# A change to a kernel

A Trainium2 kernel in Tile. Each change is traced through the code before it is run; then its result is given, and at the end why.

## The inputs

From the reference program:

~~~python
D_MODEL = 1024
BATCH = 1
SEQ = 512
DEPTH = 2
GRID_W = 64
CTX_LEN = 256
HEAD_DIM = 64
D_MIX = D_MODEL
RWKV_WIDTH = D_MIX // 4
RWKV_HEADS = RWKV_WIDTH // HEAD_DIM
RWKV_LORA_W = 64
RWKV_LORA_A = 64
RWKV_LORA_G = 128
RWKV_IN = 3 * RWKV_WIDTH + RWKV_LORA_W + RWKV_LORA_A + RWKV_LORA_G
RWKV_SPLITS = (RWKV_WIDTH, 2 * RWKV_WIDTH, 3 * RWKV_WIDTH, 3 * RWKV_WIDTH + RWKV_LORA_W, 3 * RWKV_WIDTH + RWKV_LORA_W + RWKV_LORA_A)
CONV_W = 3
GN_EPS = 64e-5
S5_WIDTH = D_MIX // 4
S5_CH = 16
S5_GROUPS = S5_WIDTH // S5_CH
S5_STATE = 64
ATT_WIDTH = D_MIX - RWKV_WIDTH - S5_WIDTH
ATT_HEADS = ATT_WIDTH // HEAD_DIM
ATT_KV_HEADS = 2
ATT_GQ = ATT_HEADS // ATT_KV_HEADS
WINDOW = 128
ATT_BLOCK = 128
ROPE_BASE = 10000.0
IN_SPLITS = (RWKV_IN, RWKV_IN + S5_WIDTH, RWKV_IN + S5_WIDTH + ATT_WIDTH, RWKV_IN + S5_WIDTH + ATT_WIDTH + ATT_KV_HEADS * HEAD_DIM)
D_IN = IN_SPLITS[-1] + ATT_KV_HEADS * HEAD_DIM
N_GROUPS = 4
EXPERTS_PER_GROUP = 8
TOP_K_EXPERT = 2
N_MOD = 6
~~~

## The kernel

This version passes the check below. Parts that the changes do not touch are left out, as marked.

~~~python
import itertools
import math
from contextlib import ExitStack
import numpy as np
import concourse.bass as bass
import concourse.tile as tile
from concourse import mybir
from concourse.masks import make_identity
F32 = mybir.dt.float32
BF = mybir.dt.bfloat16
I32 = mybir.dt.int32
F32R = mybir.dt.float32r
AF = mybir.ActivationFunctionType
ALU = mybir.AluOpType
AX = mybir.AxisListType
PSUM = bass.MemoryType.PSUM
ET = mybir.EngineType
D = 1024
CT, LT = 256, 512
T = CT + LT
# ... lines 21 to 36 left out
    def bank(self):
        return self.ps.tile([128, 512], F32, name='b_' + self.stream[0], tag='b_' + self.stream[0], bufs=self.stream[1])
# ... lines 39 to 64 left out
def mod_c(k):
# ... lines 66 to 77 left out
    nc.vector.tensor_reduce(k.sel, pm.rearrange("p g s -> p s g"), axis=AX.X, op=ALU.add)
    k.cols = []
    for l in range(2):
        bc = k.cp.tile([128, 16], F32, name='bmc%d' % l)
        nc.scalar.dma_start(bc, k.a['b_mod'][l, 0:2048].rearrange("(j p) -> p j", p=128))
        k.cols.append((k.cp.tile([128, 2, 8, 2], F32, name='cols%d' % l), bc))
def mod_unit(k, l, mp, c0, n, bufs=2):
# ... lines 85 to 97 left out
    nc.scalar.copy(r, p)
# ... lines 99 to 112 left out
def x_turn(k, xr, i, x):
    for h in range(2):
# ... lines 115 to 117 left out
        (k.nc.vector.tensor_copy if h else k.nc.scalar.copy)(xr[:, 4 * h:4 * h + 4, 128 * i:128 * i + 128], p.rearrange("p (k t) -> p k t", k=4))
def x_split(k, l, xT, xr, kk):
    nc = k.nc
    cols = k.cols[l][0]
    for q, c in ((1, slice(0, CT)), (0, slice(CT, T))):
        if kk % 4 == 3:
            nc.vector.tensor_scalar(xr[:, kk, c], xr[:, kk, c], cols[:, 1, kk, q:q + 1], cols[:, 0, kk, q:q + 1], op0=ALU.mult, op1=ALU.add)
        else:
            nc.scalar.activation(xr[:, kk, c], xr[:, kk, c], AF.Identity, bias=cols[:, 0, kk, q:q + 1], scale=cols[:, 1, kk, q:q + 1])
    (nc.scalar.copy if kk % 4 == 3 else nc.vector.tensor_copy)(xT[0][:, kk], xr[:, kk])
    (nc.gpsimd if kk % 2 else nc.vector).tensor_tensor(xT[1][:, kk], xr[:, kk], xT[0][:, kk].bitcast(F32), op=ALU.subtract)
def ln_rows(k, l):
    gb = k.cp.tile([128, 2, 8], F32, name='lnc')
    for j, n in enumerate(('ln2_g', 'ln2_b')):
# ... lines 132 to 134 left out
    V = k.nc.vector
# ... lines 136 to 142 left out
def x_tile(k, l, P, xT, i, x, cols):
    nc = k.nc
    q = 1 if i < 2 else 0
    c = slice(128 * i, 128 * i + 128)
# ... lines 147 to 149 left out
    def rest():
        ts = [P.tile([128, 4, 128], F32, name='xm', bufs=2) for _ in ps]
        for kk in range(8):
# ... lines 153 to 155 left out
            else:
                nc.scalar.activation(t, p, AF.Identity, bias=cols[:, 0, kk, q:q + 1], scale=cols[:, 1, kk, q:q + 1])
        for h, t in enumerate(ts):
            g = slice(4 * h, 4 * h + 4)
            nc.scalar.copy(xT[0][:, g, c], t)
            nc.gpsimd.tensor_tensor(xT[1][:, g, c], t, xT[0][:, g, c].bitcast(F32), op=ALU.subtract)
    return rest
def win(k, l, pp, at, load=False):
    nc = k.nc
    if (l, at) not in k.win:
# ... lines 166 to 169 left out
    if len(w) == 1 and not load:
        r = w[0]
        w[:] = [pp.tile([128, 8, 256], F32R, name='win%d' % q, bufs=2) for q in range(2)]
        nc.scalar.copy(w[0], r)
        (nc.gpsimd if at in (1, 3) else nc.vector).tensor_tensor(w[1], r, w[0].bitcast(F32), op=ALU.subtract)
    return w
def proj(k, l, pp, xT, sink, tiles, segs=SEGS):
    nc = k.nc
    skip = () if l == 0 else (0, 1, 7, 10, 11, 12, 13)
    for m in tiles:
        wt = win(k, l, pp, m // 2)
        j = m % 2
        for c0, n in segs:
# ... lines 183 to 185 left out
            for kk in range(8):
                for q, (u, v) in enumerate(((0, 0), (0, 1), (1, 0))):
# ... lines 188 to 191 left out
def rwkv_consts(k):
    nc, c = k.nc, k.cp
    k.cum, k.msk = [], []
    for d in range(2):
# ... lines 196 to 200 left out
        k.cum.append(m)
        s = c.tile([128, 2, 64], F32, name='msk%d' % d)
        st = ALU.is_gt if d == 0 else ALU.is_lt
        for h in range(2):
            r = slice(64 * h, 64 * h + 64)
            nc.vector.tensor_scalar(s[r, 0, :], k.jp[r, r], 0.0, None, op0=st)
            nc.vector.tensor_scalar(s[r, 1, :], k.jp[r, r], 0.0, None, op0=op)
        k.msk.append(s)
# ... lines 209 to 216 left out
def rwkv_weights(k, l, rp, fp):
    nc, a = k.nc, k.a
    wa = fp.tile([128, 2, 2, 256], F32, name='wa2')
    for j, n in enumerate(('w2', 'a2')):
        r, z = slice(64 * j, 64 * j + 64), slice(64 - 64 * j, 128 - 64 * j)
# ... lines 222 to 240 left out
def conv_sink(k, P, cv, cvd, m, c0, p, n):
    nc = k.nc
    o = P.tile([128, 512], F32, name='cvs', bufs=2)
    nc.scalar.activation(o[:, :n], p[:, :n], AF.Copy, scale=cv[:, m, 1:2])
# ... lines 245 to 250 left out
def rwkv(k, l, st, cvd, Y, ys, streams, fill):
    nc, tc = k.nc, k.tc
    emit_ctx = l == 0
    P = k.pool('rwA', st)
    sS, sF = ExitStack(), ExitStack()
    Q = k.pool('rwS', sS, side='right')
    Fp = k.pool('rwF', sF)
    Rp = None
    pb, wa, g2 = rwkv_weights(k, l, P, Fp)
    V, G, A = nc.vector, nc.gpsimd, nc.scalar
    rec = k.dram('rec%d' % l, [12, 2, 128, 1024])
    sca = k.dram('sca%d' % l, [12, 8, 128, 64])
    atd = k.dram('atd%d' % l, [12, 128, 2, 256])
    def sigmoid(t):
        A.activation(t, t, AF.Tanh, scale=0.5)
        V.tensor_scalar(t, t, 0.5, 0.5, op0=ALU.mult, op1=ALU.add)
    GM, VT, GL = {}, {}, {}
    SB = 3
    FS, GS = streams
    bon, Ytm = {}, {}
    inv_o = k.dram('inv_out', [96, 64, 64])
    inv_t = k.dram('inv_t', [96, 32, 32])
    batches = (((0, 1, 2), (1, 0, 5)), ((3, 4, 5), (4, 3, 2)))
# ... lines 274 to 284 stand in the diff
        Cv = Fp.tile([128, 8, 128], F32, name='cvt', bufs=3)
        m0, m1 = (0, 8) if out else (2, 7)
        k.load = nc.sync.dma_start(Cv[:, m0:m1, :], cvd[i, :, m0:m1, :])
        A.activation(Cv[0:64, 6, :], Cv[0:64, 6, :], AF.Tanh)
        if out:
            GL[i] = P.tile([128, 128], F32, name='gl%d' % i)
            A.activation(GL[i], Cv[:, 7, :], AF.Tanh, scale=0.5)
            V.tensor_scalar(GL[i], GL[i], 0.5, 0.5, op0=ALU.mult, op1=ALU.add)
        p = k.bank()
        nc.tensor.matmul(p, Cv[:, 6, :], wa[:, 0].rearrange("r d n -> r (d n)"), start=True, stop=True)
        sg = Fp.tile([128, 512], F32, name='sg', bufs=2)
        V.tensor_tensor(sg, p, pb['w0'], op=ALU.add)
        sigmoid(sg)
        p = k.bank()
        nc.tensor.matmul(p, Cv[:, 6, :], wa[:, 1].rearrange("r d n -> r (d n)"), start=True, stop=True)
        av = Fp.tile([128, 2, 256], F32, name='av', bufs=3)
        V.tensor_tensor(av.rearrange("p d n -> p (d n)"), p, pb['a0'], op=ALU.add)
        sigmoid(av)
        rk = Fp.tile([128, 512], F32, name='rk', bufs=2)
# ... lines 304 to 306 left out
        o = slice(128 * m0, 512)
        A.copy(rk[:, o], p[:, o])
# ... lines 309 to 313 left out
        A.copy(VT[i], p[:, 0:256])
        kk = Fp.tile([128, 256], F32, name='kk', bufs=2)
        sq = Fp.tile([128, 256], F32, name='sq', bufs=1)
        G.tensor_tensor(kk, kt, pb['k_k'], op=ALU.mult)
        G.tensor_tensor(sq, kk, kk, op=ALU.mult)
        ss = Fp.tile([128, 4], F32, name='ss', bufs=2)
        V.tensor_reduce(ss, sq.rearrange("p (h n) -> p h n", h=4), axis=AX.X, op=ALU.add)
# ... lines 321 to 332 left out
        A.activation(gc, pg[:, 0:8], AF.Exp)
# ... lines 334 to 336 left out
        kd = Fp.tile([128, 2, 256], F32, name='kd', bufs=3)
# ... lines 338 to 340 left out
        at = Fp.tile([128, 2, 256], F32, name='e1', bufs=3)
        e2 = Fp.tile([128, 2, 256], F32, name='e2')
        V.scalar_tensor_tensor(at, sg.rearrange("p (d n) -> p d n", d=2), EM05, cm, op0=ALU.mult, op1=ALU.add)
        A.activation(at, at, AF.Exp)
        A.activation(e2, cm, AF.Exp, scale=-1.0)
        rh = None
        if out:
            rh = Fp.tile([128, 2, 256], F32, name='e3', bufs=3)
            A.activation(rh, cm, AF.Exp)
        V.tensor_tensor(at, at, kk[:, None, :].to_broadcast([128, 2, 256]), op=ALU.mult)
        if out:
            ks = Fp.tile([128, 256], F32, name='ks', tag='sq', bufs=1)
# ... lines 353 to 356 left out
            V.tensor_reduce(bon[i], ks.rearrange("p (h n) -> p h n", h=4), axis=AX.X, op=ALU.add)
            V.tensor_tensor(rh, rh, r[:, None, :].to_broadcast([128, 2, 256]), op=ALU.mult)
        kh, bt = kd, av
        V.tensor_tensor(kh, kd, e2, op=ALU.mult)
        G.tensor_tensor(bt, av, e2, op=ALU.mult)
# ... lines 362 to 368 left out
    def back(i):
        out = emit_ctx or i >= 2
        k.stream = GS
        at, rh, bt, kh = F.pop(i)
        n = 2 if out else 1
        j = len(done) % 2
        done.append(i)
        vv = vz[j]
        nc.scalar.dma_start(vv[0:64], rec[slot[i, 0], :, 0:64, 256:512].rearrange("c t x -> t c x"))
        for d in range(2):
            z = slot[i, d]
            ar = Fp.tile([128, 2, 2, 2, 64], F32, name='ar', bufs=2)
            p = k.bank()
            for s, src in ((0, at), (1, rh))[0:n]:
                for q in range(2):
                    tr(k, p[:, 256 * s + q * 128:256 * s + q * 128 + 128], src[:, d, q * 128:q * 128 + 128])
                A.copy(ar[:, s].rearrange("p c q t -> p q c t"), p[:, 256 * s:256 * s + 256].rearrange("p (q c t) -> p q c t", q=2, c=2))
            if out:
                nc.scalar.dma_start(rec[z, :, :, 640:768].rearrange("c p x -> p c x"), ar[:, 1].rearrange("p c q t -> p c (q t)"))
            bk = bz[(2 * j + d) % 2]
            p = k.bank()
# ... lines 390 to 409 stand in the diff
            p = k.bank()
            for h in range(4):
                q, hp = divmod(h, 2)
                for cp in range(2):
                    nc.tensor.matmul(p[64 * cp:64 * cp + 64, 64 * h:64 * h + 64], sc[:, 0, cp, hp, q, :], vv[:, cp, 64 * h:64 * h + 64], start=True, stop=True)
            r1 = Fp.tile([128, 256], F32, name='r1', bufs=2)
            A.copy(r1, p[:, 0:256])
            nc.scalar.dma_start(atd[z, :, 1], r1)
    def dblk(ap, s0, q):
        return bass.AP(tensor=ap.tensor, offset=ap.offset + s0 * 4096 + 2080 * q, ap=[[4096, 24], [64, 32], [1, 32]])
    def inverse(b):
        R = 4
        Bm = Q.tile([112, 32, 32], F32, name='Bm')
        tm = Q.tile([112, 32, 32], F32, name='itm')
        Xl = Q.tile([112, R, 32], F32, name='Xl')
        Xh = Q.tile([112, 32 - R, 32], F32, name='Xh')
# ... lines 426 to 448 left out
        for q in range(2):
            f, v = slice(24 * q, 24 * q + 24), slice(64 + 24 * q, 88 + 24 * q)
# ... lines 451 to 456 left out
    def solve(i, d):
# ... lines 458 to 463 left out
        at = Q.tile([128, 2, 256], F32, name='atl', bufs=SB)
        nc.scalar.dma_start(at, atd[z])
        x = Q.tile([128, 4, 64], F32, name='x', bufs=SB)
        for cp in range(2):
# ... lines 468 to 472 left out
        for cp in range(2):
# ... lines 474 to 477 left out
            A.copy(w[v:v + 32], p[v:v + 32, 0:128].rearrange("p (h t) -> p h t", h=4))
        p = k.bank()
        for cp in range(2):
# ... lines 481 to 485 left out
        own = [slice(0, 64), slice(64, 128)]
# ... lines 487 to 489 left out
        for cp in range(2):
            p = k.bank()
            for hq, h in heads:
                hp, q = divmod(hq, 2)
                nc.tensor.matmul(p[64 * hp:64 * hp + 64, 64 * q:64 * q + 64], at[own[cp], 0, 64 * h:64 * h + 64], x[own[cp], hq, :], start=True, stop=True)
            for hq, h in heads:
                nc.tensor.matmul(p[64:128, 256 + 64 * h:320 + 64 * h], x[own[cp], hq, :], at[own[cp], 1, 64 * h:64 * h + 64], start=True, stop=True)
            A.activation(xa[:, cp], p[:, 0:128], AF.Copy, scale=-1.0)
# ... lines 498 to 501 left out
    S = [None, None]
    seen = set()
    def step(n, d):
        c = chain[d][n]
        i, cp = divmod(c, 2)
        lo = slice(64, 128)
        emit = emit_ctx or i >= 2
        S0 = S[d]
        R = Rp.tile([128, 1024], F32, name='rec%d' % d, bufs=3)
# ... lines 511 to 521 left out
        if n < 11:
            k.stream = (FS, GS)[d]
            p3 = k.bank()
            for h in (0, 2, 1, 3) if d else (1, 3, 0, 2):
                q, hp = divmod(h, 2)
                nc.tensor.matmul(p3[64 * hp:64 * hp + 64, 64 * q:64 * q + 64], kb[:, 64 * h:64 * h + 64], vu[:, 64 * h:64 * h + 64],
# ... lines 528 to 531 left out
            pv = p3[:, 0:128].rearrange("p (q v) -> p q v", q=2)
            if n:
                V.tensor_tensor(t, pv, S0[1], op=ALU.add)
            else:
                V.tensor_copy(t, pv)
# ... lines 537 to 544 left out
        if emit:
            late.append((n, d, i, cp, R, S0))
    late = []
    def output(n, d, i, cp, R, S0):
        own = slice(64 * cp, 64 * cp + 64)
        vu, rf = R[:, 256:512], R[:, 640:768]
        sc = R[:, 768:1024].rearrange("p (h t) -> p h t", h=4)
        k.stream = (FS, GS)[d]
        p4 = k.bank()
        if n:
            for q in range(2):
                nc.tensor.matmul(p4[own, 128 * q:128 * q + 128], rf[:, 64 * q:64 * q + 64], S0[0][:, q].rearrange("p h v -> p (h v)"),
                                 start=q == 0, stop=False, skip_group_check=True)
        for h in range(4):
            q, hp = divmod(h, 2)
            nc.tensor.matmul(p4[own, 64 * h:64 * h + 64], sc[:, 2 * hp + q, :], vu[:, 64 * h:64 * h + 64],
                             start=not n and h == 0, stop=True, skip_group_check=True)
# ... lines 562 to 564 left out
        if (i, cp) in seen:
            V.tensor_tensor(y[own], p4[own, 0:256], y[own], op=ALU.add)
        else:
            A.copy(y[own], p4[own, 0:256])
            seen.add((i, cp))
    def finish(tiles):
# ... lines 571 to 575 left out
        for j, i in enumerate(tiles):
            y = Ytm[i]
            V.tensor_reduce(mv[:, j], h4(y), axis=AX.X, op=ALU.add)
            V.tensor_scalar(mv[:, j], mv[:, j], 1.0 / 64, None, op0=ALU.mult)
            V.tensor_tensor(h4(y), h4(y), mv[:, j, :, None].to_broadcast([128, 4, 64]), op=ALU.subtract)
            s2 = Rp.tile([128, 256], F32, name='sq', bufs=1)
            G.tensor_tensor(s2, y, y, op=ALU.mult)
            V.tensor_reduce(vv[:, j], h4(s2), axis=AX.X, op=ALU.add)
# ... lines 584 to 586 left out
        for j, i in enumerate(tiles):
# ... lines 588 to 591 left out
            s2 = Rp.tile([128, 256], F32, name='sq', bufs=1)
            V.tensor_tensor(h4(s2), h4(VT[i]), bon[i][:, :, None].to_broadcast([128, 4, 64]), op=ALU.mult)
            G.tensor_tensor(y, y, s2, op=ALU.add)
# ... lines 595 to 601 left out
            A.copy(ys[i], p[:, 0:256].rearrange("p (m t) -> p m t", m=2))
    groups = {3: (0, 1), 9: (3, 4), 11: (2, 5)}
    def outputs(n):
        while late:
# ... lines 606 to 608 left out
    def steps(ns):
        for n in ns:
# ... lines 611 to 613 left out
            while live:
# ... lines 615 to 624 left out
    for j, i in enumerate(ahead):
# ... lines 626 to 656 left out
def rope_tables():
# ... lines 658 to 660 left out
    ang = np.concatenate([(pos // 64).astype(f)[:, None] * inv, (pos % 64).astype(f)[:, None] * inv], axis=1)
    c, s = np.cos(ang).T, np.sin(ang).T
    return np.stack([np.concatenate([c, c, c, c]), np.concatenate([-s, s, -s, s])]).astype(f)
def attn_consts(k):
# ... lines 665 to 668 left out
    for n, op in (('bl', ALU.is_lt), ('br', ALU.is_gt)):
        m = c.tile([128, 128], BF, name=n)
        nc.vector.tensor_scalar(m, k.jp, 0.0, -1e30, op0=op, op1=ALU.mult)
        k.band.append(m)
def attention(k, l, P, qd, kvd, yd, done):
    nc = k.nc
    V, A, G = nc.vector, nc.scalar, nc.gpsimd
    emit_ctx = l == 0
    sink = P.tile([128, 8], F32, name='sink')
    nc.sync.dma_start(sink, row(k.a['attn_sink'][l]).to_broadcast([128, 8]))
    vt = P.tile([128, 6, 128], F32, name='vta')
    for q in range(0, 6, 3):
        vT = P.tile([128, 384], F32, name='vT', tag='qr', bufs=1)
        nc.sync.dma_start(vT, kvd[:, 1, 128 * q:128 * q + 384])
        p = k.bank()
        for j in range(3):
            tr(k, p[:, 128 * j:128 * j + 128], vT[:, j * 128:j * 128 + 128])
        A.copy(vt[:, q:q + 3, :], p[:, 0:384].rearrange("p (j t) -> p j t", j=3))
    def rope(xs, turned, i, n):
        rp = P.tile([128, 2, 128], F32, name='rope', bufs=1)
        nc.sync.dma_start(rp, k.a['rope'][:, :, 128 * i:128 * i + 128].rearrange("s p t -> p s t"))
        G.tensor_tensor(turned, turned, rp[:, 1:2, :].to_broadcast([128, n, 128]), op=ALU.mult)
# ... lines 691 to 701 stand in the diff
        for h in range(2):
# ... lines 703 to 709 stand in the diff
        if q >= 2:
            qr = P.tile([128, 4, 128], F32, name='qr', tag='qr', bufs=1)
            for h in range(2):
                for b in range(2):
                    r = 64 * h + 32 * b
                    nc.sync.dma_start(qr[r:r + 32], qd[q, 64 * h + 32 - 32 * b:64 * h + 64 - 32 * b])
            rope([(slice(0, 128), qb)], qr, q - 2, 4)
        return qb
    def scores(u):
        qb, keys, e, v = u['qb'], u['keys'], u['e'], u['v']
        nk = len(keys)
        w = min(128 * nk, 512)
# ... lines 722 to 737 stand in the diff
                    nc.tensor.matmul(aa[r][:, 128 * c:128 * c + 128], k.idb, k.band[m], start=False, stop=True, skip_group_check=True)
            V.tensor_reduce(mx[:, 0, r:r + 1], aa[r][:, 0:w], axis=AX.X, op=ALU.max)
        sm = P.tile([128, 4, 2], F32, name='sm', bufs=3)
        src = mx[:, 0]
        if b is not None:
            V.tensor_reduce(mx[:, 1], b[:, 0:256].rearrange("p (r t) -> p r t", r=2), axis=AX.X, op=ALU.max)
            V.tensor_tensor(mx[:, 0], mx[:, 0], mx[:, 1], op=ALU.max)
        sk = sink[:, 4 * v + 2 * e:4 * v + 2 * e + 2]
        V.scalar_tensor_tensor(sm[:, 0], src, 0.125, sk, op0=ALU.mult, op1=ALU.max)
        V.tensor_scalar(sm[:, 1], sm[:, 0], -1.0, None, op0=ALU.mult)
        G.tensor_tensor(sm[:, 3], sk, sm[:, 0], op=ALU.subtract)
        A.activation(sm[:, 3], sm[:, 3], AF.Exp)
        s2 = P.tile([128, 2, 2], F32, name='s2', bufs=3)
        pr = P.tile([128, 2, 640], F32, name='pr', bufs=2)
        for r in range(2):
            A.activation(pr[:, r, 0:w], aa[r][:, 0:w], AF.Exp, bias=sm[:, 1, r:r + 1], scale=0.125, accum_out=s2[:, 0, r:r + 1])
            if b is not None:
                A.activation(pr[:, r, 512:640], b[:, 128 * r:128 * r + 128], AF.Exp, bias=sm[:, 1, r:r + 1], scale=0.125, accum_out=s2[:, 1, r:r + 1])
        G.tensor_tensor(sm[:, 2], sm[:, 3], s2[:, 0], op=ALU.add)
        if b is not None:
            G.tensor_tensor(sm[:, 2], sm[:, 2], s2[:, 1], op=ALU.add)
        V.reciprocal(sm[:, 2], sm[:, 2])
        for r in range(2):
            V.tensor_scalar(pr[:, r, 0:128 * nk], pr[:, r, 0:128 * nk], sm[:, 2, r:r + 1], None, op0=ALU.mult)
        u['pr'] = pr
    PT = {}
    def turn(u):
        pr, nk = u['pr'], len(u['keys'])
        for c0 in range(0, nk, 2):
            p = k.bank()
            n = min(2, nk - c0)
            for c in range(n):
                for r in range(2):
                    tr(k, p[:, 256 * c + 128 * r:256 * c + 128 * r + 128], pr[:, r, 128 * (c0 + c):128 * (c0 + c) + 128])
            t = P.tile([128, 512], F32, name='pt', bufs=6)
            (A.copy if c0 % 4 else V.tensor_copy)(t[:, 0:256 * n], p[:, 0:256 * n])
            PT[u['v'], c0 // 2] = t
    def values(u):
        q, keys, e = u['q'], u['keys'], u['e']
        nk = len(keys)
# ... lines 778 to 781 left out
        for c in range(nk):
            for v in range(2):
                nc.tensor.matmul(o[64 * v:64 * v + 64, 0:256], vt[:, keys[c][0], 64 * v:64 * v + 64],
                                 PT[v, c // 2][:, 256 * (c % 2):256 * (c % 2) + 256], start=c == 0, stop=c == nk - 1)
        A.copy(ob[:, 256 * e:256 * e + 256], o[:, 0:256])
# ... lines 787 to 789 left out
    tiles = [(q, [(0, None), (1, None)]) for q in range(2)] if emit_ctx else []
    for i in range(4):
        keys = [(0, None), (1, None)]
        if i > 0:
            keys.append((i + 1, 0))
        if i < 3:
            keys.append((i + 3, 1))
        keys.append((i + 2, None))
        tiles.append((2 + i, keys))
    prev = None
    for q, keys in tiles:
        qb, ob = query(q), {}
        for e in range(2):
            for v in range(2):
                u = dict(q=q, keys=keys, e=e, v=v, qb=qb, ob=ob)
# ... lines 805 to 815 left out
    V = k.nc.vector
# ... lines 817 to 820 left out
    V.tensor_scalar(t, r, 1.4426950408889634, MAGIC, op0=ALU.mult, op1=ALU.add)
# ... lines 822 to 824 left out
    V.tensor_scalar(t, t, 127.0, 8388608.0, op0=ALU.add, op1=ALU.mult)
# ... lines 826 to 828 left out
    V.tensor_scalar(p, r, cs[7], cs[6], op0=ALU.mult, op1=ALU.add)
    for j in range(5, -1, -1):
        V.tensor_tensor(p, p, r, op=ALU.mult)
        V.tensor_scalar(p, p, cs[j], None, op0=ALU.add)
    V.tensor_tensor(out, p, i.bitcast(F32), op=ALU.mult)
# ... lines 834 to 840 left out
def s5_params(k, P, Z):
    nc, a = k.nc, k.a
    V, A, G = nc.vector, nc.scalar, nc.gpsimd
    N = 64
    pk = Z.tile([128, 44, N], F32, name='s_pk')
    ar, ai, ais, rc, rs, m8, cr, cs = pk[:, 0:9], pk[:, 9:18], pk[:, 18:27], pk[:, 27:34], pk[:, 34:41], pk[:, 41], pk[:, 42], pk[:, 43]
# ... lines 847 to 850 left out
    for n in ('re', 'im'):
# ... lines 852 to 857 left out
        A.copy(z[n], p[:, 0:N])
    def new(n, w=N):
        return P.tile([128, w], F32, name=n)
    def mul(o, x, y):
        V.tensor_tensor(o, x, y, op=ALU.mult)
# ... lines 863 to 866 left out
    V.tensor_scalar(q, r, 0.15915494309189535, MAGIC, op0=ALU.mult, op1=ALU.add)
    V.tensor_scalar(q, q, -MAGIC, None, op0=ALU.add)
    for c in (-6.28125, -1.9340515136718750e-3, -1.2556659146741148e-6):
        V.scalar_tensor_tensor(r, q, c, r, op0=ALU.mult, op1=ALU.add)
# ... lines 871 to 873 left out
    A.activation(ph[:, 0], r, AF.Sin, scale=0.5)
    mul(ph[:, 0], ph[:, 0], ph[:, 0])
    V.tensor_scalar(ph[:, 0], ph[:, 0], -2.0, 1.0, op0=ALU.mult, op1=ALU.add)
    V.memset(ar[:, 0], 1.0)
    V.memset(ai[:, 0], 0.0)
    mul(ar[:, 1], mag, ph[:, 0])
# ... lines 880 to 883 left out
        V.tensor_tensor(o_r, o_r, t, op=ALU.subtract)
        mul(o_i, x_r, y_i)
        mul(t, x_i, y_r)
        V.tensor_tensor(o_i, o_i, t, op=ALU.add)
    t4 = P.tile([128, 4, N], F32, name='s_t4')
    for n in (1, 2, 4):
        b = [128, n, N]
        cmul(ar[:, n + 1:2 * n + 1], ai[:, n + 1:2 * n + 1], ar[:, 1:n + 1], ai[:, 1:n + 1],
             ar[:, n:n + 1].to_broadcast(b), ai[:, n:n + 1].to_broadcast(b), t4[:, 0:n])
# ... lines 893 to 907 left out
    V.tensor_tensor(den, den, t, op=ALU.add)
    V.reciprocal(den, den)
    nr = new('s_nr')
    V.tensor_scalar(nr, ar[:, 1], -1.0, None, op0=ALU.add)
    mul(cr, nr, z['re'])
    mul(t, ai[:, 1], z['im'])
    V.tensor_tensor(cr, cr, t, op=ALU.add)
# ... lines 915 to 917 left out
    V.tensor_tensor(ci, ci, t, op=ALU.subtract)
# ... lines 919 to 929 left out
def s5_bc(k, l, P):
    nc, a = k.nc, k.a
    V, A = nc.vector, nc.scalar
    B = []
    for n in range(2):
# ... lines 935 to 937 left out
        B.append(t)
    C = []
    for n in range(2):
# ... lines 941 to 947 left out
        A.copy(u.rearrange("p g c -> p (g c)"), p[:, 0:256])
        C.append(u)
# ... lines 950 to 952 left out
def s5_z(pk, B, C):
    return dict(ar=pk[:, 0:9], ai=pk[:, 9:18], ais=pk[:, 18:27], rc=pk[:, 27:34], rs=pk[:, 34:41], m8=pk[:, 41], cr=pk[:, 42], cs=pk[:, 43], B=B, C=C)
def s5_tables(k, l, d, qt, z, P, Kc):
    nc = k.nc
    V, A, G = nc.vector, nc.scalar, nc.gpsimd
    gd = slice(16 * d + 4 * qt, 16 * d + 4 * qt + 4)
    gh = slice(4 * qt, 4 * qt + 4)
# ... lines 960 to 966 left out
        V.tensor_tensor(bb[n], bb[n], t, op=ALU.add if n == 0 else ALU.subtract)
# ... lines 968 to 974 left out
    order = (lambda x: rev(pw(x, 0, 8))) if d == 0 else (lambda x: pw(x, 0, 8))
    V.tensor_tensor(ep, order(z['ar'])[:, :, :, None].to_broadcast(s4), bb[0][:, :, None, :].to_broadcast(s4), op=ALU.mult)
    V.tensor_tensor(tp, order(z['ais'])[:, :, :, None].to_broadcast(s4), bb[1][:, :, None, :].to_broadcast(s4), op=ALU.mult)
    G.tensor_tensor(ep, ep, tp, op=ALU.add)
# ... lines 979 to 982 left out
    A.copy(em[0], p.rearrange("p (g x) -> p g x", g=4))
    pv = p.rearrange("p (g h x) -> p g h x", g=4, h=2)
    for h in range(2):
        V.tensor_copy(em[1][:, :, 64 * h:64 * h + 64], pv[:, :, 1 - h, :])
# ... lines 987 to 992 left out
    V.tensor_tensor(l1, pw(z['ar'], 0, 9)[:, :, :, None].to_broadcast(s9), c1[:, :, None, :].to_broadcast(s9), op=ALU.mult)
    V.tensor_tensor(t9, pw(z['ai'], 0, 9)[:, :, :, None].to_broadcast(s9), c2[:, :, None, :].to_broadcast(s9), op=ALU.mult)
    G.tensor_tensor(l1, l1, t9, op=ALU.add)
# ... lines 996 to 1002 left out
    pv = p[0:16].rearrange("p (g x) -> p g x", g=4)
    mid, far = (pv[:, :, 0:16], pv[:, :, 16:128]) if d == 0 else (pv[:, :, 112:128], pv[:, :, 0:112])
    V.tensor_tensor(Kc[:, :, 112:128], Kc[:, :, 112:128], mid, op=ALU.add)
    A.copy(Kc[:, :, 128:240] if d == 0 else Kc[:, :, 0:112], far)
    return w
def s5_turns(k, qt, z, P):
    V, G = k.nc.vector, k.nc.gpsimd
    C = P.tile([128, 2, 4, 96], F32, name='s_C', bufs=1)
    S = P.tile([128, 2, 4, 96], F32, name='s_S', bufs=1)
# ... lines 1012 to 1015 left out
    while n < 96:
# ... lines 1017 to 1024 left out
        V.tensor_tensor(t1, t1, x, op=ALU.subtract)
        G.tensor_tensor(t2, S[:, :, :, 0:e], pc, op=ALU.mult)
        G.tensor_tensor(y, C[:, :, :, 0:e], pS, op=ALU.mult)
        G.tensor_tensor(t2, t2, y, op=ALU.add)
# ... lines 1029 to 1031 left out
def s5(k, l, P, pk, BC, uF, yd):
    nc, a = k.nc, k.a
    V, A, G = nc.vector, nc.scalar, nc.gpsimd
# ... lines 1035 to 1042 left out
    zT = P.tile([128, 2, T], F32, name='s_zT')
# ... lines 1044 to 1057 left out
    for n, (qt, d) in enumerate(turn):
# ... lines 1059 to 1073 left out
        for g in range(4):
            p = py[0:96, 128 * g:128 * g + 128]
            for q, (lhs, tab) in enumerate(zip(E, (w['l1'][:, g, 1:9, :], w['l2'][:, g]))):
                nc.tensor.matmul(p, lhs[:, g, :], tab if d == 0 else tab[:, ::-1, :], start=d == 0 and q == 0 and g == 0, stop=False, skip_group_check=True)
        if d == 1:
            for g in range(4):
                nc.tensor.matmul(py[0:96, 128 * g:128 * g + 128], u[:, g, :], M[:, g, :], start=False, stop=True, skip_group_check=True)
            A.activation(zt[:, :, 4 * (qt % 2):4 * (qt % 2) + 4, :], py[0:96, :].rearrange("p (g t c) -> p t g c", g=4, t=8), AF.Gelu_apprx_tanh)
        yield 'r'
        if d == 1 and qt % 2:
            for t0 in (0, 4):
# ... lines 1085 to 1087 left out
                A.copy(zT[:, qt // 2, :].rearrange("p (j t) -> p t j", t=8)[:, t0:t0 + 4, :], p[:, 0:384].rearrange("p (t j) -> p t j", t=4))
            yield 'o'
    for m in range(2):
        for c0, n in SEGS[0 if emit_ctx else 1:]:
# ... lines 1092 to 1095 left out
            A.activation(sg[:, :n], p[:, :n], AF.Sigmoid, bias=gb[:, m:m + 1])
# ... lines 1097 to 1099 left out
def s5_chunks(k, P, u):
    A = k.nc.scalar
    ut = P.tile([96, 8, 8, 16], F32, name='s_ut', bufs=1)
    for s0 in (0, 4):
# ... lines 1104 to 1106 left out
        A.copy(ut[:, :, s0:s0 + 4, :], p[0:96, :].rearrange("p (s g c) -> p g s c", s=4, g=8))
    uT = P.tile([128, 8, 96], F32, name='s_uT', bufs=2)
    for q in range(2):
# ... lines 1110 to 1112 left out
        A.copy(uT[:, 4 * q:4 * q + 4, :], p[:, 0:384].rearrange("p (g j) -> p g j", g=4))
    return uT
def s5_scan(k, d, qt, z, P, w, uT):
    nc = k.nc
    V, G = nc.vector, nc.gpsimd
    E = P.tile([128, 4, 96], F32, name='s_E', bufs=2)
    E2 = P.tile([128, 4, 96], F32, name='s_E2', bufs=2)
    segs = ((0, slice(0, 96)),) if d == 0 else ((0, slice(31, None, -1)), (32, slice(95, 31, -1)))
    for n, dst in ((0, E), (1, E2)):
# ... lines 1122 to 1124 left out
        pv = p[:, 0:384].rearrange("p (g j) -> p g j", g=4)
        tab = w['C'] if n == 0 else w['S']
        for m0, js in segs:
            src = pv[:, :, js]
            m = slice(m0, m0 + src.shape[2])
            V.tensor_tensor(dst[:, :, m], src, tab[:, :, m], op=ALU.mult)
    G.tensor_tensor(E, E, E2, op=ALU.add)
# ... lines 1132 to 1136 left out
    for dst, tab, eng in ((GC, w['C'], V), (GS, w['S'], G)):
        if d == 0:
            V.memset(dst[:, :, 0], 0.0)
            eng.tensor_tensor(dst[:, :, 1:96], E2[:, :, 0:95], tab[:, :, 0:95], op=ALU.mult)
        else:
            V.memset(dst[:, :, 31], 0.0)
            eng.tensor_tensor(dst[:, :, 30::-1], E2[:, :, 0:31], tab[:, :, 0:31], op=ALU.mult)
            eng.tensor_tensor(dst[:, :, 95:31:-1], E2[:, :, 31:95], tab[:, :, 31:95], op=ALU.mult)
    return GC, GS
def brow(k, P, name, src, n=D, bufs=1):
# ... lines 1147 to 1149 left out
class Route:
    def __init__(self, k, l, P, NT):
        nc, a, self.k, self.l, self.P, self.W = k.nc, k.a, k, l, P, k.cp
# ... lines 1153 to 1164 left out
    def new(self, n, s, dt=F32, bufs=2):
        return self.P.tile(s, dt, name='r_' + n, bufs=bufs)
    def logits(self, j, hT):
# ... lines 1168 to 1173 left out
        nc.scalar.copy(lt, p[:, 0:128])
# ... lines 1175 to 1178 left out
    def choose(self, ts):
        k, nc, new, L = self.k, self.k.nc, self.new, self.L
        V = nc.vector
        def along(x, sh):
            return x[:, :, None].to_broadcast(sh)
        def first(out, val, n, rev):
# ... lines 1185 to 1187 left out
            V.tensor_reduce(m, t, axis=AX.X, op=ALU.max)
# ... lines 1189 to 1192 left out
        V.tensor_reduce(gm, g, axis=AX.X, op=ALU.max)
        V.tensor_tensor(gd, g, along(gm, s4), op=ALU.subtract)
        nc.scalar.activation(ge, gd, AF.Exp)
# ... lines 1196 to 1199 left out
        V.tensor_reduce(e8, sel.rearrange("p t g j -> p t j g"), axis=AX.X, op=ALU.add)
        V.tensor_reduce(m1, e8, axis=AX.X, op=ALU.max)
        V.tensor_tensor(e8, e8, along(m1, s8), op=ALU.subtract)
# ... lines 1203 to 1205 left out
        V.tensor_reduce(d, e8b, axis=AX.X, op=ALU.max)
        V.tensor_tensor(e8b, e8b, along(d, s8), op=ALU.subtract)
# ... lines 1208 to 1212 left out
        A = new('A', [128, 2, 32], BF)
        V.tensor_tensor(A, Ef[:, 0], Ef[:, 1], op=ALU.add)
        V.tensor_reduce(gs, ge, axis=AX.X, op=ALU.add)
        nc.scalar.activation(d, d, AF.Exp)
        V.scalar_tensor_tensor(den, d, 1.0, gs, op0=ALU.add, op1=ALU.mult)
# ... lines 1218 to 1220 left out
        def rank():
# ... lines 1222 to 1230 left out
            V.tensor_reduce(pf, tm, axis=AX.X, op=ALU.add)
# ... lines 1232 to 1235 left out
            for j, t in enumerate(ts):
                for i in range(2):
                    s = nc.gpsimd.indirect_dma_start(out=self.tab, out_offset=bass.IndirectOffsetOnAxis(ap=pos[:, i, j:j + 1], axis=0),
                                                     in_=k.tokd[:, t, i, :], in_offset=None)
                    for r in self.scat:
                        k.tc.declare_no_dep(s.ins, r.ins, reason="every token and choice has a row of its own")
                    self.scat.append(s)
        return rank
    def finish(self):
        k, nc, W = self.k, self.k.nc, self.W
        V = nc.vector
# ... lines 1247 to 1251 left out
        V.tensor_tensor(cnt, self.base, k.eb, op=ALU.subtract)
        V.tensor_tensor(tv, cnt[:, :, None].to_broadcast([128, 32, 11]), k.thr[:, None, :].to_broadcast([128, 32, 11]), op=ALU.is_gt)
        V.tensor_reduce(nf, tv, axis=AX.X, op=ALU.add)
# ... lines 1255 to 1258 left out
        V.tensor_reduce(np2, nf.rearrange("p (j h) -> p j h", h=2), axis=AX.X, op=ALU.max)
# ... lines 1260 to 1270 left out
        pi, pv = p[:, 0:16 * NB].rearrange("p (b j) -> p b j", j=16), p[:, 16 * NB:48 * NB].rearrange("p (b e) -> p b e", e=32)
# ... lines 1272 to 1275 left out
        for o in range(NB):
            tr(k, pv[:, o, :], tf[:, o].rearrange("e h s -> e (h s)"))
        dx = W.tile([128, NB, 32], I32, name='dx')
        V.tensor_copy(dx, pv)
# ... lines 1280 to 1282 left out
        while s < 32:
# ... lines 1284 to 1288 left out
        G = nc.gpsimd
        V.tensor_tensor(lv, ce[:, None, :].to_broadcast([128, 24, 32]), k.cnt[:, :, None].to_broadcast([128, 24, 32]), op=ALU.is_le)
        V.tensor_reduce(li[:, 0], lv, axis=AX.X, op=ALU.add)
        V.tensor_tensor(lv, lv, ce[:, None, :].to_broadcast([128, 24, 32]), op=ALU.mult)
        V.tensor_reduce(li[:, 1], lv, axis=AX.X, op=ALU.max)
# ... lines 1294 to 1302 left out
def mixing(k, l, sO, sR, before, yd, ys, x_src, x1, hd, NTOK):
    nc, a = k.nc, k.a
    V, G, A = nc.vector, nc.gpsimd, nc.scalar
# ... lines 1306 to 1321 left out
    def part(i):
# ... lines 1323 to 1335 left out
        for h in range(2):
            c = slice(512 * h, 512 * h + 512)
# ... lines 1338 to 1343 left out
    for _ in range(2):
        ready.append(parts.pop(0))
# ... lines 1346 to 1348 left out
    P = k.pool('mix', sR, side='right')
    R = k.pool('route', sR, side='right')
# ... lines 1351 to 1365 left out
    def norm(i):
# ... lines 1367 to 1382 left out
        for h in range(2):
            c = slice(512 * h, 512 * h + 512)
# ... lines 1385 to 1391 left out
        r = slice(128 * (i - t0), 128 * (i - t0) + 128)
# ... lines 1393 to 1395 left out
        for q in range(2):
# ... lines 1397 to 1399 left out
            (A.copy if q else V.tensor_copy)(hT[:, 4 * q:4 * q + 4, :], p.rearrange("p (k t) -> p k t", k=4))
        def affine():
            V.tensor_scalar(sb[:, 1:2], mv[:, 0:1], sb[:, 0:1], -1.0, op0=ALU.mult, op1=ALU.mult)
            A.activation(t, t, AF.Identity, bias=sb[:, 1:2], scale=sb[:, 0:1])
# ... lines 1404 to 1409 left out
    while groups:
        g = groups[0]
        if all(i in ys and i in ready for i in g):
            groups.pop(0)
            for j, i in enumerate(g):
                hT, late = norm(i)
                while pend:
                    pend.pop(0)()
                rt.logits(j, hT)
                (pend if groups else rt.late).append(late)
# ... lines 1420 to 1424 left out
        else:
            if parts:
                ready.append(parts.pop(0))
                part(ready[-1])
            while pend:
# ... lines 1430 to 1432 left out
    while pend:
# ... lines 1434 to 1436 left out
NB = 3
# ... lines 1438 to 1462 left out
def tokens_T(k, M, xg):
# ... lines 1464 to 1467 left out
    for q in range(2):
        p = k.bank()
        pv = p.rearrange("p (k t) -> p k t", k=4)
        for kk in range(4):
            tr(k, pv[:, kk, 0:n], xv[:, 4 * q + kk, :])
        (nc.scalar.copy if q else nc.vector.tensor_copy)(xT[:, 4 * q:4 * q + 4, :], pv[:, :, 0:n])
    return xT
def ffn_up(k, M, xT, wg, wu, more=''):
# ... lines 1476 to 1485 left out
def ffn_down(k, M, a, wd, dst, yb, gate, more=''):
# ... lines 1487 to 1491 left out
    cp = nc.vector.tensor_copy(aT, pa[:, 0:256].rearrange("p (j x) -> p j x", j=2))
    py = k.bank()
    for q in range(4):
        h, j = divmod(q, 2)
        for s in range(2):
            mm = nc.tensor.matmul(py[64 * s:64 * s + 64, :], aT[:, j, 64 * h:64 * h + 64], wd[:, q, 512 * s:512 * s + 512], start=q == 0, stop=q == 3)
    y = M.tile([128, 512], F32, name='y' + more, bufs=2 if more else 3)
    ev = nc.scalar.copy(y, py) if gate is None else nc.vector.tensor_tensor(y, py, gate, op=ALU.mult)
    sc = nc.gpsimd.indirect_dma_start(out=yb, out_offset=bass.IndirectOffsetOnAxis(ap=dst, axis=0), in_=y, in_offset=None,
                                      bounds_check=3071, oob_is_err=False)
    k.tc.declare_no_dep(sc.ins, group=yb.tensor.name, reason="rows of another choice")
    k.tc.add_to_no_dep_group(yb.tensor.name, sc.ins)
    return mm, cp, ev, sc
class Weights:
    def __init__(self, k, l, *pools):
        a = k.a
        self.k, self.tiles, self.n, self.ws, self.after = k, [], 0, {}, None
        for P in pools:
            self.add(P, (0, 1, 2))
        self.src = [(a['expert_w_gate'][l], {'k': 8}, FE), (a['expert_w_up'][l], {'k': 8}, FE), (a['expert_w_down'][l], {'p': 128}, D)]
    def add(self, P, order):
        for j in range(3):
            P.tile([128, 4096], F32, name='w%d' % j)
        self.tiles += [(P, j) for j in order]
    def tile(self):
        P, j = self.tiles[self.n % len(self.tiles)]
        self.n += 1
        return P.tile([128, 4096], F32, name='w%d' % j)
    def fetch(self, e, j):
# ... lines 1521 to 1524 left out
        if self.after is not None:
            self.k.tc.add_manual_dep(f.ins, self.after.ins.name, mybir.DependencyInfo(mybir.DependencyClass.Sync, mybir.DependencyReason.DATA),
                                     reason="the first expert's tokens go first")
            self.after = None
        return v
    def get(self, e):
        w = self.ws.setdefault(e, [])
        while len(w) < 3:
            w.append(self.fetch(e, len(w)))
        return w
AHEAD = 3
def token_rows(k, M):
    xg = [M.tile([128, D], F32, name='xg%d' % q) for q in range(AHEAD)]
    xo = [M.tile([128, D], F32, name='xo%d' % q) for q in range(3)]
    for j, x in enumerate(xg + xo):
        (k.nc.gpsimd if j % 2 else k.nc.vector).memset(x, 0.0)
    return xg, xo
def gathers(k, rt, wts, hd, NTOK, xg, xo):
    nc, tc = k.nc, k.tc
    def gather(out, idx):
        return nc.gpsimd.indirect_dma_start(out=out, out_offset=None, in_=hd, in_offset=bass.IndirectOffsetOnAxis(ap=idx, axis=0),
# ... lines 1546 to 1557 left out
    with tc.issue_after(gs[-1].ins):
        for j, b in ((0, 1), (0, 2), (1, 1)):
            others(j, b)
    wts.after = gs[0]
    return gather, first, more, others
def experts(k, l, M, wts, rt, yb, xg, xo, gather, first, more, others):
# ... lines 1564 to 1571 left out
    for e in range(NE + 1):
# ... lines 1573 to 1583 left out
        with ExitStack() as late:
            for x in ffn_down(k, M, act.pop(c), w[2], rt.dx[:, 0, c:c + 1], yb, gate):
                late.enter_context(tc.issue_after(x.ins))
# ... lines 1587 to 1610 left out
def combine(k, l, P, w, yb, x1, put):
    nc, a = k.nc, k.a
    V, G, A = nc.vector, nc.gpsimd, nc.scalar
# ... lines 1614 to 1625 left out
    for i in range(t0, 6):
        t = i - t0
        uvx[i] = [P.tile([128, D], F32, name='c' + n, bufs=6) for n in 'uvx']
        for y, r in zip(uvx[i], (yf[t * 128:t * 128 + 128, :], yf[768 + t * 128:768 + t * 128 + 128, :], x1[t * 128:t * 128 + 128])):
            nc.sync.dma_start(y, r)
        if t == 1 and l == 0:
            gts.append(rows(mr[0, 3]))
        elif t == 1:
            gb = rows(a['ln2_g'][l]), rows(a['ln2_b'][l])
    def scale(i):
        A.activation(uvx[i][0], uvx[i][0], AF.Copy, scale=w[:, 0, i - t0:i - t0 + 1])
# ... lines 1637 to 1642 left out
    def moments(i):
# ... lines 1644 to 1647 left out
        V.scalar_tensor_tensor(u, x, ALPHA, u, op0=ALU.mult, op1=ALU.add)
# ... lines 1649 to 1653 left out
        uvx[i].append(sb)
    rest = {}
    def norm(i):
        u, v, x, sb = uvx[i]
        A.activation(u, u, AF.Identity, bias=sb[:, 1:2], scale=sb[:, 0:1])
# ... lines 1659 to 1662 left out
    for i in range(t0, 11):
        for j, f in ((1, outputs), (4, follow), (2, moments), (3, norm), (0, scale)):
# ... lines 1665 to 1671 left out
def s5_sink(k, uF):
    def sink(m, c0, p, n):
        k.nc.scalar.copy(uF[:, m - 8, c0:c0 + n], p[:, :n])
    return sink
def input_side(k, l, W, pk, BC, xT, uF):
    nc = k.nc
    dr = {n: k.dram(n + str(l), s) for n, s in (('cvd', [6, 128, 8, 128]), ('qd', [6, 128, 4, 128]), ('kvd', [128, 2, T]), ('yd', [6, 128, 8, 128]))}
    with ExitStack() as st:
        S = k.pool('s5', st)
        cv = conv_weights(k, l, S)
        def sink(m, c0, p, n):
# ... lines 1683 to 1686 left out
            nc.scalar.copy(o[:, :n], p[:, :n])
            if m < 14:
                to_tiles(k, dr['qd'], m - 10, c0, n, o, nc.scalar)
            else:
                nc.gpsimd.dma_start(dr['kvd'][:, m - 14, c0:c0 + n], o[:, :n])
        with k.tc.manual_schedule(engines={ET.PE}):
            if uF is None:
                uF = S.tile([128, 2, T], F32, name='uF')
# ... lines 1695 to 1699 left out
            for n, step in enumerate(s5(k, l, S, pk, BC, uF, dr['yd'])):
# ... lines 1701 to 1708 left out
                for _ in itertools.islice(tiles, u[j % len(u)]):
# ... lines 1710 to 1714 left out
def trunk(tc, a, out):
    k = K(tc, a)
    nc = k.nc
    with ExitStack() as st:
        k.cp = k.pool('c', st)
# ... lines 1720 to 1728 left out
        x2 = k.dram('x2', [T, D])
        gb = ln_rows(k, 0)
        sX, sZ = ExitStack(), ExitStack()
        X = k.pool('xt', sX, side='right')
        xT = [X.tile([128, 8, T], F32R, name='xT%d' % q) for q in range(2)]
# ... lines 1734 to 1736 left out
        with ExitStack() as s1:
# ... lines 1738 to 1741 left out
            xr = z.tile([128, 8, T], F32, name='xr')
            with ExitStack() as s2:
                mp = k.pool('mod', s2)
                k.stream = ('x', 3)
                pk = s5_params(k, k.pool('s5t', s2), Z)
# ... lines 1747 to 1764 left out
        for l in range(2):
            NTOK = T if l == 0 else LT
# ... lines 1767 to 1777 left out
            with ExitStack() as s1:
# ... lines 1779 to 1781 left out
                att = attention(k, l, k.pool('att', sA, side='right'), dr['qd'], dr['kvd'], dr['yd'], done)
                def before(i=None):
                    for _ in iter(lambda: i in done or next(att, True), True):
# ... lines 1785 to 1789 left out
                def fill(at):
# ... lines 1791 to 1794 left out
                    with tc.issue_after(k.load.ins):
                        for _ in itertools.islice(att, n):
# ... lines 1797 to 1799 left out
                    for _ in itertools.islice(mixes, x):
# ... lines 1801 to 1804 left out
                while not k.rest:
                    next(mixes)
            with ExitStack() as s1:
# ... lines 1808 to 1812 left out
                while not k.normed:
                    next(mixes)
                with tc.issue_after(k.store.ins):
                    wts.get(1)
                *_, rt = mixes
# ... lines 1818 to 1822 left out
                with ExitStack() as s2:
                    psum(s2)
                    k.stream = ('m', 8)
                    wts.add(k.pool('wc', s2, side='right'), (1, 2, 0))
                    experts(k, l, k.pool('moe', s2), wts, rt, yb, *rows, *gs)
            if l == 0:
                sX = ExitStack()
                X = k.pool('xt', sX, side='right')
                xT = [X.tile([128, 8, T], F32R, name='xT%d' % q) for q in range(2)]
                W = k.pool('win', sX, side='right')
                uF = W.tile([128, 2, T], F32, name='uF')
            with ExitStack() as s1:
# ... lines 1835 to 1837 left out
                def put(i, n, g, b):
# ... lines 1839 to 1843 left out
                    if l == 0:
# ... lines 1845 to 1847 left out
                        def more():
                            rest()
                            if i % 2:
                                for m in (8, 9):
                                    todo[m % 2 if i < 5 else 0].append(lambda m=m: list(proj(k, 1, W, xT, lambda *x: todo[1].append(lambda: s5_sink(k, uF)(*x)), (m,), ((128 * i - 128, 256),))))
# ... lines 1853 to 1865 left out
def kernel(**inputs):
# ... lines 1867 to 1870 left out
    for name in _INS + ['rope']:
        a = rope_tables() if name == 'rope' else np.ascontiguousarray(inputs[name])
# ... lines 1873 to 1879 left out
~~~

## The check

Each version is built for the chip and then run in the instruction-level simulator with its race detector on. The run must end, and the outputs must be finite and agree with the reference within bounds. A version can fail by a data race, a semaphore race, a deadlock, NaN or inf, wrong values, a read of memory that it has not written, or a refusal by the build. The simulator fills memory that was never written with NaN and refuses most reads of bytes that still belong to an earlier tile. Tile gives a tile its slot at its first write; tiles of one tag take their slots in the order in which the code first writes them, while other ready work may be reordered; a deadlock over slots is found when the kernel is built.

## Change 1, to the kernel above

~~~diff
--- before.py
+++ after.py
@@ -274,11 +274,9 @@
     slot = {(i, d): 6 * b + 3 * d + j for b in range(2) for d in range(2) for j, i in enumerate(batches[b][d])}
     F, done = {}, []
     vz = [Fp.tile([128, 2, 256], F32, name='vz%d' % j) for j in range(2)]
-    bz = [Fp.tile([128, 2, 2, 2, 2, 64], F32, name='bz%d' % j) for j in range(2)]
+    bz = [Fp.tile([128, 2, 2, 2, 64], F32, name='bz%d' % j) for j in range(2)]
     for j in range(2):
         G.memset(vz[j][64:128], 0.0)
-        for hp in range(2):
-            G.memset(bz[j][64 - 64 * hp:128 - 64 * hp, hp], 0.0)
     def front(i):
         out = emit_ctx or i >= 2
         k.stream = FS
@@ -390,20 +388,18 @@
             for s, src in ((0, bt), (1, kh)):
                 for q in range(2):
                     tr(k, p[:, 256 * s + q * 128:256 * s + q * 128 + 128], src[:, d, q * 128:q * 128 + 128])
-                pv = p[:, 256 * s:256 * s + 256].rearrange("p (q c t) -> p q c t", q=2, c=2)
-                for hp in range(2):
-                    r_ = slice(64 * hp, 64 * hp + 64)
-                    A.copy(bk[r_, hp, :, :, 1 - s, :], pv[r_])
+                A.copy(bk[:, :, :, 1 - s, :], p[:, 256 * s:256 * s + 256].rearrange("p (q c t) -> p q c t", q=2, c=2))
             sc = Fp.tile([128, 2, 2, 2, 2, 64], F32, name='sc', bufs=2)
+            pvs = [k.bank().rearrange("p (c q s t) -> p c q s t", c=2, q=2, s=2) for _ in range(2)]
+            for q in range(2):
+                for cp in range(2):
+                    for hp in range(2):
+                        r_ = slice(64 * hp, 64 * hp + 64)
+                        nc.tensor.matmul(pvs[hp][:, cp, q, 0:n, :], bk[r_, q, cp].rearrange("p s t -> p (s t)"),
+                                         ar[r_, 0:n, cp, q, :], start=True, stop=True)
             for hp in range(2):
-                p = k.bank()
-                pv = p.rearrange("p (c q s t) -> p c q s t", c=2, q=2, s=2)
-                for q in range(2):
-                    for cp in range(2):
-                        nc.tensor.matmul(pv[:, cp, q, 0:n, :], bk[:, hp, q, cp].rearrange("p s t -> p (s t)"),
-                                         ar[:, 0:n, cp, q, :], start=True, stop=True)
                 for s in range(n):
-                    V.tensor_tensor(sc[:, s, :, hp], pv[:, :, :, s, :], k.msk[d][:, None, s:s + 1, :].to_broadcast([128, 2, 2, 64]), op=ALU.mult)
+                    V.tensor_tensor(sc[:, s, :, hp], pvs[hp][:, :, :, s, :], k.msk[d][:, None, s:s + 1, :].to_broadcast([128, 2, 2, 64]), op=ALU.mult)
             nc.sync.dma_start(sca[z].rearrange("a p t -> p a t"), sc[:, 0].rearrange("p c h q t -> p (c h q) t"))
             if out:
                 nc.sync.dma_start(rec[z, :, :, 768:1024].rearrange("c p x -> p c x"), sc[:, 1].rearrange("p c h q t -> p c (h q t)"))
@@ -691,11 +687,9 @@
         for r, x in xs:
             V.tensor_tensor(x, x, rp[r, 0:1, :].to_broadcast([r.stop - r.start, n, 128]), op=ALU.mult)
             V.tensor_tensor(x, x, turned[r], op=ALU.add)
-    kz = P.tile([128, 2, 2, T], F32, name='kz')
+    kz = P.tile([128, 2, T], F32, name='kz')
     for h in range(2):
-        r = slice(64 * h, 64 * h + 64)
-        (G if h else V).memset(kz[r, :, 1 - h, :], 0.0)
-        nc.sync.dma_start(kz[r, :, h, :], kvd[:, 0, :].rearrange("(v p) t -> p v t", p=64))
+        nc.sync.dma_start(kz[64 * h:64 * h + 64], kvd[:, 0, :].rearrange("(v p) t -> p v t", p=64))
     for i in range(4):
         t = P.tile([128, 2, 128], F32, name='kr', tag='qr', bufs=1)
         c = slice(CT + 128 * i, CT + 128 * i + 128)
@@ -703,7 +697,7 @@
             for b in range(2):
                 nc.sync.dma_start(t[64 * h + 32 * b:64 * h + 32 * b + 32],
                             kvd[:, 0, c].rearrange("(v b p) t -> b p v t", p=32, b=2)[1 - b])
-        rope([(slice(64 * h, 64 * h + 64), kz[64 * h:64 * h + 64, :, h, c]) for h in range(2)], t, i, 2)
+        rope([(slice(0, 128), kz[:, :, c])], t, i, 2)
     def query(q):
         qb = P.tile([128, 4, 128], F32, name='qb', bufs=2)
         nc.sync.dma_start(qb, qd[q])
@@ -722,16 +716,24 @@
         mx = P.tile([128, 2, 2], F32, name='mx', bufs=3)
         aa = [k.bank(), k.bank()]
         b = k.bank() if nk > 4 else None
-        for r in range(2):
-            c = 0
-            while c < nk:
-                f = c + 1
-                while f < nk and f != 4 and keys[f][0] == keys[f - 1][0] + 1:
-                    f += 1
+        runs, c = [], 0
+        while c < nk:
+            f = c + 1
+            while f < nk and f != 4 and keys[f][0] == keys[f - 1][0] + 1:
+                f += 1
+            runs.append((c, f))
+            c = f
+        order = [[x for x in runs if x[0] >= 4] + [x for x in runs if x[0] < 4], runs]
+        for x in zip(*order):
+            for r, (c, f) in enumerate(x):
+                q = slice(64 * r, 64 * r + 64)
                 dst = aa[r][:, 128 * c:128 * f] if c < 4 else b[:, 128 * r:128 * r + 128]
-                nc.tensor.matmul(dst, qb[:, 2 * v + e, :], kz[:, v, r, 128 * keys[c][0]:128 * keys[f - 1][0] + 128],
-                                 start=c == 0 or (c == 4 and r == 0), stop=True, skip_group_check=True)
-                c = f
+                mm = nc.tensor.matmul(dst, qb[q, 2 * v + e, :], kz[q, v, 128 * keys[c][0]:128 * keys[f - 1][0] + 128],
+                                      start=c == 0 or (c == 4 and r == 0), stop=True, skip_group_check=True)
+                if c == 4:
+                    if r:
+                        k.tc.add_manual_dep(mm.ins, fifth.ins.name, mybir.DependencyInfo(mybir.DependencyClass.Sync, mybir.DependencyReason.DATA), reason="one bank")
+                    fifth = mm
         for r in range(2):
             for c, (t, m) in enumerate(keys):
                 if m is not None:
~~~

### Trace

1. The hunks, in order.
- `bz` shrinks from [128,2,2,2,2,64] to [128,2,2,2,64] (the `hp` axis goes) and its zeroing memsets are removed.
- `back`: one `A.copy` per `s` into `bk`; two banks `pvs` taken together from stream `GS`; the score matmuls contract over 64 partitions `r_`; the mask multiplies read `pvs[hp]`.
- `kz` shrinks to [128,2,T]; its memsets go; each half is loaded by one DMA.
- The key `rope` call passes one slice of 128 partitions.
- `scores`: `runs` and `order` are built, the matmuls use `qb[q]` and `kz[q]` with 64 partitions, and a manual dependency joins the two writes into bank `b`.

2. Is every byte of `bk` written without the memsets? `A.copy(bk[:, :, :, 1 - s, :], ...)` for s=0 fills index 1 and for s=1 fills index 0, on all 128 partitions, shape [128,2,2,64] on both sides. The matmul reads `bk[r_, q, cp]` as (s t) = 128 contiguous columns. Both copies come before it in every `back`, so nothing unwritten is read. The removed memsets carried only a GpSimd write of `bz`; `G.memset(vz[j][64:128], 0.0)` stays.

3. Are the sums the same? Before, `bk[:, hp]` was zero outside partitions 64hp..64hp+63, so the 128-row contraction equalled the 64-row one over `r_`. Now `bk[r_, q, cp]` and `ar[r_, 0:n, cp, q, :]` both start at partition 0 (hp=0) or 64 (hp=1). The Trainium skill, "TensorE: Matmul & The Clock Gate", states that the row tile follows the operands' start partition, at 0/32/64/96. Start 64 is legal. `solve` has the same form in `at[own[cp], 0, ...]` with `x[own[cp], hq, :]`.

4. Banks in `back`. Trips: (q0,cp0,hp0) writes `pvs[0]` columns 0..127 from row tile 0; (q0,cp0,hp1) writes `pvs[1]` from row tile 64; the last, (q1,cp1,hp1), writes `pvs[1]` columns 384..511. Each bank sees one row tile only. Each matmul has `start=True, stop=True` on its own columns, so clearing the bits harms no open sum. With n=1 only s=0 is written and only s=0 is read.

5. Do two live banks deadlock the tag? `pvs[0]` and `pvs[1]` are first written alternately, and in the code `pvs[0]` is read only after all eight matmuls, so in the written order both hold a slot at once. The earlier transposed bank is released by the `A.copy` into `bk`, which needs no new bank. The depth of `GS` is set in lines left out; two slots suffice by the printed lines.

6. `kz` and `rope`. h=0 loads `kz[0:64]`, h=1 loads `kz[64:128]`, each [64,2,768] from the same source, covering the tile. `rope` now has r = 0:128, x = `kz[:, :, c]` of [128,2,128], `rp[r, 0:1, :]` broadcast to [128,2,128], `turned[r]` = [128,2,128]. All inputs start at partition 0. The arithmetic equals the two half calls.

7. `runs` by hand.
- Context tiles, keys 0,1: runs = [(0,2)], both orders equal.
- i=0, keys 0,1,3,2: runs (0,2),(2,3),(3,4); `b` is None.
- i=1, keys 0,1,2,4,3: (0,3),(3,4),(4,5).
- i=2, keys 0,1,3,5,4: (0,2),(2,3),(3,4),(4,5).
- i=3, keys 0,1,4,5: (0,2),(2,4).
Both lists in `order` hold the same runs, so `zip` drops none.

8. Issue order for i=1. r0 (4,5) into `b[:, 0:128]`, start true, `fifth = mm`; r1 (0,3) into `aa[1]`, start true; r0 (0,3) into `aa[0]`, start true; r1 (3,4); r0 (3,4); r1 (4,5) into `b[:, 128:256]`, start false. `fifth` is bound on the first trip, before `if r:` uses it. The rebinding of `q` is local to `scores`, which unpacks no `q`.

9. Written-bits. In each `aa[r]` the c=0 run is still the first write and clears the bank; later runs land on clear bits in disjoint columns and overwrite. In `b` the r0 write clears the bank on all four quadrants and sets columns 0..127; r1 overwrites columns 128..255. The Trainium skill, "PSUM — Partial Sum Buffer", gives this idiom and states that matmuls start and complete in program order. The first-write order of the tag becomes `b`, `aa[1]`, `aa[0]`; all three were live together before as well, so three slots remain enough.

10. Two row tiles into bank `b`. r0 writes from row tile 0, r1 from row tile 64. The same page warns that different row tiles must not access one bank at once and that software must synchronize them. The line `k.tc.add_manual_dep(mm.ins, fifth.ins.name, ...Sync...)` has the argument order used in `fetch`, where the later `f.ins` waits on `self.after`. So r1 waits for r0 to complete, and that pair is closed.

11. The neighbour that follows: the mask matmul `nc.tensor.matmul(aa[r][:, 128 * c:128 * c + 128], k.idb, k.band[m], start=False, ...)`. `k.band[m]` is [128,128], so it uses all 128 rows, while the score writes into `aa[r]` now use 64 rows. Is this a second unsynchronized pair of row tiles on one bank? For i=0 the issue ends with r0 (3,4) into `aa[0]` on rows 0..63 and r1 (3,4) into `aa[1]` on rows 64..127; then the mask goes into `aa[0]` at c=2, then into `aa[1]`. The mask matmul occupies rows 0..127, which include the rows of either earlier write. The tiling concurrency in step 3's page is among matmuls on distinct row groups; the collision warning is for row tiles of one tiling mode. Rows that overlap are not such a pair, so queue order holds them. For the change of tile size between the two, the Trainium skill does not say.

12. The mask must add, not overwrite. The 64-row score matmul has 128 output partitions, so it sets the bits of its columns on all quadrants, and no later start clears `aa[r]`. The masked columns (c=2, c=3) always lie in `aa`, since the unmasked key `(i + 2, None)` comes last. The mask accumulates as before.

13. Slot reuse across row tiles. A bank written from row tile 64 returns to the tag only after its VectorE or ScalarE readers finish, and those wait on the matmul; the next writer is thus ordered behind it. SBUF use only falls.

14. Weighing. No unwritten read, no changed sum and no cleared accumulation were found. The riskiest new access is r1's write into `b[:, 128:256]` from the other row tile, closed by the `add_manual_dep` line with `Sync`. Residual risks, in order: the 64-row and 128-row writes into `aa[r]` being flagged as a bank conflict, then the depth of `GS`. The version is expected to pass.

Verdict before the run: it passes the check (chance of passing: 72 in 100).

### Result

The version failed with a data race.

~~~text
PsumBankConflict: PSUM bank conflict (core 0): PE WRITE(b_a_5148) and the earlier PE WRITE(b_a_5148) both use PSUM bank 5, partitions 0-31, and nothing orders them: the earlier instruction is PE instruction #1919 and engine PE is only synchronized with PE instructions through #1914. PSUM collision: two Tensor Engine matmuls from different row tiles (stationary operands at SBUF partitions 0 and 64, tiling mode 64x128) write the same PSUM bank quadrant (partitions 0-127 and 0-127) without ordering. The PE array runs different row tiles of one tiling mode concurrently; on trn2 this is NRT error 1004 (PSUM_COLLISION) at 4 or more fp32 columns per matmul and silently wrong sums at 1-2 columns.
Prior Instruction I-5149 :  PE Matmult wait:S[DVE_49]>=857 out=[dt.float32@b_a_5148_set:[[512, 128], [1, 128]]] in=[dt.float32@kz_2812_set+384:[[1536, 64], [1, 128]], dt.float32@qb_5133_set:[[512, 64], [1, 128]]] start_tensor_calc=True stop_tensor_calc=True tile_size=(64, 128) tile_position=(0, 0) 
Current Instruction I-5154 :  PE Matmult out=[dt.float32@b_a_5148_set+128:[[512, 128], [1, 128]]] in=[dt.float32@kz_2812_set+98688:[[1536, 64], [1, 128]], dt.float32@qb_5133_set+32768:[[512, 64], [1, 128]]] start_tensor_calc=False stop_tensor_calc=True tile_size=(64, 128) tile_position=(64, 0)  update:S[PE_49]+=2
~~~

## Trying a fix

The message sets I-5154, row tile 64, against the earlier I-5149, row tile 0; both write `b_a_5148`, bank 5. I-5149 is PE #1919, and PE is synchronized only through #1914. They are the r0 and r1 score matmuls at `c == 4`, first and last of the six that i=1 issues. Step 10 took the `add_manual_dep` line as closing them, but I-5154 prints no wait: the edge between two PE instructions left only queue order, whereas the line in `fetch` orders a DMA. Slicing `qb[q]` and `kz[q]` to 64 rows created the two row tiles. One repair is to put a real wait between the writes. A VectorE maximum of r0's columns between them supplies it; a fourth bank might exceed the stream's unprinted depth. `pvs` and the `at[own[cp]]` matmuls of `solve` keep one row tile per bank.

~~~diff
--- before.py
+++ after.py
@@ -729,10 +729,8 @@
                 q = slice(64 * r, 64 * r + 64)
                 dst = aa[r][:, 128 * c:128 * f] if c < 4 else b[:, 128 * r:128 * r + 128]
-                mm = nc.tensor.matmul(dst, qb[q, 2 * v + e, :], kz[q, v, 128 * keys[c][0]:128 * keys[f - 1][0] + 128],
-                                      start=c == 0 or (c == 4 and r == 0), stop=True, skip_group_check=True)
+                nc.tensor.matmul(dst, qb[q, 2 * v + e, :], kz[q, v, 128 * keys[c][0]:128 * keys[f - 1][0] + 128],
+                                 start=c == 0 or (c == 4 and r == 0), stop=True, skip_group_check=True)
                 if c == 4:
-                    if r:
-                        k.tc.add_manual_dep(mm.ins, fifth.ins.name, mybir.DependencyInfo(mybir.DependencyClass.Sync, mybir.DependencyReason.DATA), reason="one bank")
-                    fifth = mm
+                    V.tensor_reduce(mx[:, 1, r:r + 1], dst, axis=AX.X, op=ALU.max)
         for r in range(2):
             for c, (t, m) in enumerate(keys):
@@ -743,5 +741,4 @@
         src = mx[:, 0]
         if b is not None:
-            V.tensor_reduce(mx[:, 1], b[:, 0:256].rearrange("p (r t) -> p r t", r=2), axis=AX.X, op=ALU.max)
             V.tensor_tensor(mx[:, 0], mx[:, 0], mx[:, 1], op=ALU.max)
         sk = sink[:, 4 * v + 2 * e:4 * v + 2 * e + 2]
~~~

The r0 maximum waits for r0's matmul, and r1's write into the same tile waits for that VectorE read, since Tile serializes two engines within a bank. The chain therefore covers the matmul's completion. Each column of `mx[:, 1]` still gets the same maximum, and three banks remain enough. The open risks are a tracker that orders disjoint columns differently from that rule, and a later conflict between 64-row and 128-row writes; i=0 already issued such mask writes before this point. Chance of passing: 84 in 100.

The patched version passed the check.

The run confirms that the VectorE read between the two writes orders them; the patched version was not run on a chip. It cures the fault: r1's matmul waits for a maximum that needs r0's matmul. The cost is that one maximum over both halves of `b` becomes two, and that r1's fifth-key matmul, with the TensorE work queued behind it, waits for the first. The claim on `solve` is printed for its `at[own[cp]]` matmuls; its left-out lines are not covered by it. A bank per row tile is another mend, depth allowing.

## Why change 1 failed

The rule is in the message and in the Trainium skill, "PSUM — Partial Sum Buffer": different row tiles of one tiling mode must not write one bank quadrant unsynchronized. In the original kernel the zero-padded `kz` let both writes use all 128 rows, so queue order sufficed. An overlap on a chip would raise error 1004 at 128 columns. Whether this pair overlaps with four matmuls between them is not run.

The trace in hindsight. Step 10 found the pair and closed it wrongly: "So r1 waits for r0 to complete, and that pair is closed." It assumed that a `Sync` edge always becomes a semaphore wait, resting only on the argument order in `fetch`. There `self.after` is `gs[0]`, whose definition is left out but which the printed `gather` shows to be most likely a GpSimd gather DMA, so that use says nothing about two matmuls. Here both `mm` and `fifth` come from `nc.tensor.matmul`, one engine queue, and Tile orders such a pair by that queue only. A safe form is one PSUM tile per row tile, as `back` has in `pvs[hp]`, or a dependent access by another engine between the writes, as the patched version has.

Step 14 repeats the error in "closed by the `add_manual_dep` line". The runs of step 7 and the issue order of step 8 for i=1 match the message. The residual risk of step 11, the 128-row mask matmul after 64-row writes into `aa[r]`, remains in the patched version and was not flagged; on a chip it is not run.

To carry over. When a change narrows matmuls to 64-row or 32-row tiles, list every PSUM bank quadrant written from more than one row tile, as here from start partitions 0 and 64. For row tiles of one tiling mode, check that each has its own bank there, or that a real wait for the earlier matmul's completion or an explicit drain stands between the writes, such as the wait that another engine's dependent access to the bank brings. A manual dependency between two TensorE matmuls is no proof that a semaphore wait is emitted.
